# A change to a kernel

A Trainium2 kernel in raw Bass. Each change is traced through the code before it is run; then its result is given, and at the end why.

## The inputs

From the reference program:

~~~python
D_MODEL = 1024
BATCH = 1
SEQ = 256
DEPTH = 2
N_A = DEPTH // 2
N_B = DEPTH - N_A
CONV_W = 3
N_HEADS = 8
HEAD_DIM = D_MODEL // N_HEADS
BLOCK = 256
TOPK = 3
Q_CHUNK = 32
ROT_DIM = HEAD_DIM // 4
ROPE_THETA = 500000.0
MEM_LEN = 256
MEM_HEADS = 4
MEM_HEAD_DIM = D_MODEL // MEM_HEADS
D_FF = ((8 * D_MODEL + 3 * 256 - 1) // (3 * 256)) * 256
EPS = 1e-6
DEPTH_2 = 1
DN_HEADS = 8
DN_HEAD_DIM = 128
DN_WIDTH = DN_HEADS * DN_HEAD_DIM
CONV_K = 5
CHUNK = 64
MLA_HEADS = 8
Q_LORA = 512
KV_LORA = 256
NOPE_DIM = 128
ROPE_DIM = 64
V_DIM = 128
QK_DIM = NOPE_DIM + ROPE_DIM
MLA_WIDTH = MLA_HEADS * V_DIM
ROPE_THETA_2 = 10000.0
Q_BLOCK = 128
N_EXPERTS = 16
CAPACITY_FACTOR = 2
D_EXPERT = 1024
N_BRANCHES = 2
N_MOD = 6
IN_SPLITS = (3 * DN_WIDTH,
             DN_WIDTH,
             2 * DN_HEADS,
             2 * DN_HEADS,
             Q_LORA,
             KV_LORA,
             ROPE_DIM,
             N_BRANCHES * D_MODEL)
N_IN = sum(IN_SPLITS)
def setup_inputs(seed=0):
    out = dict(first_inputs(seed))
    for name, value in second_inputs(seed + 1).items():
        if name != "x":
            out[name + "_2"] = value
    return out
def setup_inputs(seed=0):
    import zlib
    import numpy as np
    out = dict(_drawn_inputs(seed))
    spreads = {}
    factors = {'norm_mem': 8.0,
     'norm_memkv': 8.0,
     'norm_ffn': 3.278,
     'norm_final': 2.714,
     'kv_norm': 8.0,
     'b_mod_2': 4.165,
     'g_mix_2': 5.612,
     'a_log_2': 2.745,
     'dn_o_gain_2': 8.0,
     'q_gain_2': 8.0,
     'w_uq_2': 3.131,
     'kv_gain_2': 8.0,
     'g_ffn_2': 5.005}
    for name, (base, spread) in spreads.items():
        noise = np.random.default_rng([zlib.crc32(name.encode()), seed]).standard_normal(out[name].shape)
        drawn = base * np.exp(spread * noise) if base else spread * noise
        out[name] = __import__('jax').numpy.asarray(drawn.astype(out[name].dtype))
    for name, factor in factors.items():
        out[name] = (out[name] * factor).astype(out[name].dtype)
    return out
~~~

## The kernel

This version passes the check below. Parts that the changes do not touch are left out, as marked.

~~~python
import math
import concourse.bass as bass
import numpy as np
from concourse import mybir
ALU = mybir.AluOpType
ACT = mybir.ActivationFunctionType
F32 = mybir.dt.float32
F32R = mybir.dt.float32r
I32 = mybir.dt.int32
AX_X = mybir.AxisListType.X
P = 128
EPS = 1e-6
# ... lines 13 to 16 left out
BANK = 512
SEQ = 256
D = 1024
KT = D // P
TT = SEQ // P
D_FF = 2816
FT = D_FF // P
ROT = 32
# ... lines 25 to 31 left out
N_EXP = 16
CAP = 2 * SEQ // N_EXP
# ... lines 34 to 38 left out
class Queue:
# ... lines 40 to 42 left out
    def do(self, fn, *after):
        self.n += 1
        def run(e):
            for sem, value in after:
                e.wait_ge(sem, value)
            fn(e).then_inc(self.sem, 1)
        self.ops.append(run)
        return (self.sem, self.n)
    def raw(self, fn):
        self.ops.append(fn)
# ... lines 53 to 59 left out
    def link_but_one(self, ins, last=False):
# ... lines 61 to 64 left out
def build(nc, A, out):
    sbuf_at = {}
    top = [0]
    def place(name, shape, dt, offset=None):
        size = 4 * int(np.prod(shape[1:]))
        if offset is None:
            offset = top[0]
            top[0] += (size + 31) // 32 * 32
        sbuf_at[name] = offset
        return nc.alloc_sbuf_tensor_at(name, list(shape), dt, offset=BASE + offset)
    BASE = (nc.sbuf_base + 63) // 64 * 64
    S = {n: nc.alloc_semaphore(n) for n in (
# ... lines 77 to 79 left out
    raw_in = [nc.alloc_semaphore(f"raw_in{s}") for s in range(RING)]
# ... lines 81 to 85 left out
    bank = [nc.alloc_psum_tensor(f"bank{b}", [P, BANK], F32) for b in range(8)]
    G = bank[:4]
    X = bank[4:]
    raw = [place(f"w_raw{s}", [P, CHUNK_W], F32) for s in range(RING)]
    whi = [place(f"w_hi{s}", [P, CHUNK_W], F32R) for s in range(RING)]
    wlo = [place(f"w_lo{s}", [P, CHUNK_W], F32R, offset=sbuf_at[f"w_raw{s}"]) for s in range(RING)]
    side = [place(f"w_mod{s}", [P, 2, D], F32) for s in range(RING)]
    ident = place("ident", [P, P], F32)
# ... lines 94 to 96 left out
    neg_half = place("neg_half", [P, 4], F32)
# ... lines 98 to 100 left out
    rope1 = place("rope1", [ROT, 2, SEQ], F32)
# ... lines 102 to 105 left out
    xn = place("xn", [P, TT, D], F32)
# ... lines 107 to 115 left out
        bank = 0
# ... lines 117 to 120 left out
        return (S["act_evac"], st.evac_a)
    def dve_evacs():
        return (S["dve_evac"], st.evac_v)
    bank_free = [[] for _ in range(4)]
    def finish(rows_done):
        stored = nc.alloc_semaphore("stored")
# ... lines 127 to 133 stand in the diff
            e.wait_ge(stored, 16 * TT)
        sp.raw(store)
        with nc.Block() as block:
            for engine, queue in ((block.tensor, pe), (block.scalar, act), (block.vector, dve),
                                  (block.gpsimd, pool), (block.sync, sp)):
                def run(e, queue=queue):
                    for op in queue.ops:
                        op(e)
                engine(run)
# ... lines 143 to 155 left out
        (dst, src), = parts
# ... lines 157 to 161 left out
    def load_chunks(n, source, base, beside=None):
        def run(e):
            def one(c, u):
                slot = (base + u) % RING
                m = base + c
                e.wait_ge(S["chunk_used"], m + 1)
                for dst, src in halves(source(c, raw[slot])):
                    e.dma_start(dst, src).then_inc(raw_in[slot], 16)
                if beside and c in beside:
                    beside[c](e)
            if beside:
                for c in range(n):
                    one(c, c % RING)
            else:
                loop(e, n, one)
        sp.raw(run)
    def hi_split(e, m, slot):
# ... lines 179 to 181 left out
        e.activation(whi[slot][:, 0:w], raw[slot][:, 0:w], ACT.Copy).then_inc(S["hi_ready"], 1)
# ... lines 183 to 191 left out
    def gemm(n, source, pe_chunk, act_chunk=None, dve_chunk=None, ready=(), act_ready=(),
# ... lines 193 to 200 left out
        st.bank = (b0 + n) % RING
        by_dve = dve_chunk is not None and banks_of != "act"
        evac, e0 = (S["dve_evac"], ev) if by_dve else (S["act_evac"], ea)
        free = [list(bank_free[(b0 + c) % RING]) for c in range(RING)]
        for c in range(max(0, n - RING), n):
            bank_free[(b0 + c) % RING] = [(evac, e0 + c + 1)]
# ... lines 207 to 231 left out
        def runner(split, chunk, waits, sem, evbase, links, chain):
            def run(e):
                def one(c, u):
                    splits(e, c, u, split)
                    if chunk is not None:
                        if isinstance(c, int) and c == 0:
                            for s_, v_ in waits:
                                e.wait_ge(s_, v_)
                        e.wait_ge(S["chunk_used"], RING + base + c + 1)
                        ch = Chain(e, chain[0], chain[1] + c * links)
                        chunk(e, c, (u + b0) % RING, ch).then_inc(sem, 1)
                        assert ch.k == links, (ch.k, links)
                if chunk is not None and n >= 2 * RING:
                    for s_, v_ in waits:
                        e.wait_ge(s_, v_)
                loop(e, n, one)
            return run
# ... lines 249 to 259 left out
    def chunk_in_parts(source, parts, bk=None, act_chunk=None, dve_chunk=None, act_ready=(), dve_ready=(), dve_links=0, by_dve=False):
        base, ea, ev, slot = st.n, st.evac_a, st.evac_v, st.n % RING
        bk = st.bank if bk is None else bk
# ... lines 263 to 266 left out
        st.bank = (bk + 1) % RING
        free = list(bank_free[bk])
        bank_free[bk] = [(S["dve_evac"], ev + 1) if by_dve else (S["act_evac"], ea + 1)]
# ... lines 270 to 314 left out
    def fm_chunk(bh, bl, width=256, kts=KT):
        def chunk(e, c, u, slot):
            for f in range(width // P):
                dst = G[u][:, f * SEQ:(f + 1) * SEQ]
                for k in range(kts):
                    if f == 0:
                        wait_tile(e, k)
                    lo, hi_ = k * width + f * P, k * width + (f + 1) * P
                    e.matmul(dst, whi[slot][:, lo:hi_], bh[:, k, :], start=(k == 0), stop=False)
                    e.matmul(dst, whi[slot][:, lo:hi_], bl[:, k, :], start=False, stop=False)
                    ins = e.matmul(dst, wlo[slot][:, lo:hi_], bh[:, k, :], start=False,
                                   stop=(k == kts - 1))
            return ins
        return chunk
    def tm_chunk(bh, bl, width=256, kts=KT):
        def chunk(e, c, u, slot):
            for t in range(TT):
                dst = G[u][:, t * width:(t + 1) * width]
                for k in range(kts):
                    if t == 0:
                        wait_tile(e, k)
                    xs = slice(t * P, (t + 1) * P)
                    w0, w1 = whi[slot][:, k * width:(k + 1) * width], wlo[slot][:, k * width:(k + 1) * width]
                    e.matmul(dst, bh[:, k, xs], w0, start=(k == 0), stop=False)
                    e.matmul(dst, bh[:, k, xs], w1, start=False, stop=False)
                    ins = e.matmul(dst, bl[:, k, xs], w0, start=False, stop=(k == kts - 1))
            return ins
# ... lines 342 to 366 left out
    def copy_tm(dst, width=256, first=0):
# ... lines 368 to 370 left out
    def add_tm(dst, width=256):
        def chunk(e, c, u, ch):
            d = dst[:, :, bass.ds(c * width, width)]
            return e.tensor_tensor(d, d, G[u][:, :].rearrange("p (t n) -> p t n", t=TT), ALU.add)
# ... lines 375 to 379 left out
    for n_, k_ in VROWS:
# ... lines 381 to 387 left out
    misc = nc.alloc_semaphore("vectors_in")
    mix_in = nc.alloc_semaphore("first_gain_in")
    x_in = nc.alloc_semaphore("x_in")
    pos_in = nc.alloc_semaphore("positions_in")
# ... lines 392 to 399 left out
    def load_vectors(e):
        for n_, k_ in VROWS[1:]:
# ... lines 402 to 410 left out
        for j, nm in enumerate(("positions", "positions_2")):
            e.dma_start(pos_i[:, j, :], A[nm].broadcast_to((ROPE_2, SEQ))).then_inc(pos_in, 16)
    MISC = (misc, 16 * (len(VROWS) + 4))
    t_ones = pool.do(lambda e: e.memset(ones[:, :], 1.0))
    t_nh = pool.do(lambda e: e.memset(neg_half[:, :], -0.5))
# ... lines 416 to 422 left out
    for sw, n_ in ((swap1, ROT), (swap2, ROPE_2)):
# ... lines 424 to 430 left out
    for n_ in range(4):
        dve.raw(lambda e, n_=n_: e.memset(small[:, 164 + n_:165 + n_], 0.0).then_inc(S["chunk_used"], 1))
    act.do(lambda e: e.activation(small[:, 160:161], neg_half[:, 0:1], ACT.Square), t_nh)
    for n_ in range(4):
        dve.raw(lambda e, n_=n_: e.memset(small[:, 179 + n_:180 + n_], 0.0).then_inc(S["act_evac"], 1))
        dve.raw(lambda e, n_=n_: e.memset(small[:, 168 + n_:169 + n_], 0.0).then_inc(S["dve_evac"], 1))
        dve.raw(lambda e, n_=n_: e.memset(small[:, 172 + n_:173 + n_], 0.0).then_inc(S["lo_ready"], 1))
# ... lines 438 to 441 left out
    def rstd_rows(src, ready, width, half=None, by_act=False):
# ... lines 443 to 448 left out
        b_ = act.do(lambda e: e.activation(xn[:, 1, 0:width], src[:, 1, :], ACT.Square,
                                           accum_out=ss[:, 1:2]), *(half or ready))
# ... lines 451 to 479 left out
    def split_features(toks, gain, bias, free, also=(), into=None, behind=None, whole=None):
# ... lines 481 to 513 left out
    def norm_to_features(src, ready, gain, bias, free, vector=None, whole=None):
# ... lines 515 to 518 left out
        return split_features(turn_rows(xn, rows), gain, bias, free, whole=whole)
    def attention(heads, kts, scale, score, v, pbuf, ptbuf, ready, causal=None, free=(), vector=None, beside=None):
# ... lines 521 to 530 left out
        def softmax(h, ts):
# ... lines 532 to 546 left out
            for t_ in range(TT):
                te = act.do(lambda e, t_=t_: e.activation(
                    p3[:, t_, :], src[:, t_, :], ACT.Exp, bias=nb[:, t_:t_ + 1], scale=scale,
                    accum_out=den[:, t_:t_ + 1]), t, *wfree)
# ... lines 551 to 633 left out
    mod_used = nc.alloc_semaphore("mod_used")
    side_in = [nc.alloc_semaphore(f"mod_in{s}") for s in range(RING)]
# ... lines 636 to 639 left out
        n_ = MOD_ORDER.index(v_)
# ... lines 641 to 647 left out
        n_ = MOD_ORDER.index(v_)
        free = list(bank_free[3]) + [t_cw] if j == 0 else []
# ... lines 650 to 668 left out
    mem_in = nc.alloc_semaphore("mem_in")
# ... lines 670 to 672 left out
    for t_ in range(TT):
# ... lines 674 to 714 left out
    for j, dst in enumerate((bpair[:, 0:8], bpair[:, 8:16], xgain)):
        dve.do(lambda e, j=j, dst=dst: e.tensor_copy(dst.rearrange("p (c h) -> p c h", h=2), by_pair[:, j, :, :]))
# ... lines 717 to 751 left out
    for j, (tab, n_) in enumerate(((rope1, ROT), (rope2, ROPE_2))):
# ... lines 753 to 774 left out
    def ffn(l, prepare=None, between=None, after_bank=None):
# ... lines 776 to 781 left out
        ta = act_evacs()
# ... lines 783 to 801 left out
        for b in DOWN_BANKS:
            t_, hf = b // 2, b % 2
# ... lines 804 to 812 left out
    down_bank = nc.alloc_semaphore("down_bank")
    down_n = {"n": 0}
    def down(n, source, beside, held):
        n0 = down_n["n"]
        down_n["n"] += 4
        free = [list(w) for w in bank_free]
        all_gated = dve_evacs()
        def chunk(e, c, u, slot):
            if c == 1:
                e.wait_ge(*all_gated)
            last = c == n - 1
            for kb in ([(kk, b) for b in DOWN_BANKS for kk in range(2)] if last else
                       [(kk, b) for kk in range(2) for b in DOWN_BANKS]):
                kk, b = kb
                if c == 0 and kk == 0:
                    for w in free[b]:
                        e.wait_ge(*w)
                k = 2 * c + kk
                for t_ in (b // 2,):
                    for hf in (b % 2,):
                        dst = G[2 * t_ + hf][:, :]
                        w0 = whi[slot][:, kk * D + hf * BANK:kk * D + (hf + 1) * BANK]
                        w1 = wlo[slot][:, kk * D + hf * BANK:kk * D + (hf + 1) * BANK]
                        xh, xl = a_hi[:, k, t_ * P:(t_ + 1) * P], a_lo[:, k, t_ * P:(t_ + 1) * P]
                        e.matmul(dst, xh, w0, start=(k == 0), stop=False)
                        e.matmul(dst, xh, w1, start=False, stop=False)
                        ins = e.matmul(dst, xl, w0, start=False, stop=(k == 2 * n - 1))
                if last and kk == 1 and b != DOWN_BANKS[-1]:
                    ins.then_inc(down_bank, 1)
            return ins
# ... lines 843 to 846 left out
    def gemm_straight(n, source, chunk, beside, held=0):
        base = st.n
        load_chunks(n, source, base, beside)
        def run_pe(e):
            for c in range(n):
                e.wait_ge(S["hi_ready"], base + c + 1)
                e.wait_ge(S["lo_ready"], RING + base + c + 1)
                chunk(e, c, c % RING, (base + c) % RING).then_inc(S["chunk_used"], 1)
        pe.raw(run_pe)
        def ahead(split, n):
            def run(e):
                loop(e, n, lambda c, u: split(e, base + c + AHEAD, (base + u + AHEAD) % RING))
# ... lines 859 to 882 left out
    tx, tx1, _ = ffn(0)
# ... lines 884 to 910 left out
    gt = place("gt", [P, 2, D], F32, offset=F0)
# ... lines 912 to 918 left out
    gt_in, gfin_in = nc.alloc_semaphore("gt_in"), nc.alloc_semaphore("gfin_in")
    def load_late(e):
        for w in mem_done:
            e.wait_ge(*w)
        for j, v_ in enumerate((2, 5)):
            e.dma_start(gtb[:, j, :], A["b_mod_2"][:, v_ * D:(v_ + 1) * D].broadcast_to((P, D))).then_inc(gt_in, 16)
        e.dma_start(gfin[:, :], A["norm_final"].rearrange("(a d) -> a d", a=1).broadcast_to((P, D))).then_inc(gfin_in, 16)
        for j, nm in enumerate(("a_log_2", "dt_bias_2")):
            e.dma_start(dtb[:, j, :], A[nm].rearrange("a b c -> a (b c)").broadcast_to((P, 16))).then_inc(gfin_in, 16)
    act.raw(load_late)
    def modulation_prepare():
        after = [all_used(), dve_evacs()]
# ... lines 931 to 999 left out
    dve.raw(lambda e, m=st.n + AHEAD - 1: lo_split(e, m, m % RING))
    for t_ in range(TT):
# ... lines 1002 to 1052 left out
    conv_silu = nc.alloc_semaphore("conv_silu")
    class Conv:
# ... lines 1055 to 1067 left out
        def chunk(self, c, in_parts=False):
            if c == 0:
                for b in range(2):
                    for o_ in (0, SEQ + 2):
                        self.tz = dve.do(lambda e, b=b, o_=o_: e.memset(pad[:, b, :, o_:o_ + 2], 0.0), *self.free)
            self.padded[c] = (S["act_evac"], st.evac_a + 1)
            self.turned[c] = (S["dve_evac"], st.evac_v + 1)
            if c:
                Conv.silus += 1
                self.silu[c - 1] = (conv_silu, Conv.silus)
            def act_pad(e, c_, u, ch):
                if c:
                    self.silu_of(e, c - 1)
                if c >= 2:
                    e.wait_ge(*self.turned[c - 2])
                return e.activation(pad[:, c % 2, :, 2:2 + SEQ], G[u][:, :].rearrange("p (k t) -> p k t", k=2), ACT.Copy)
            def dve_conv(e, c_, u, ch):
                e.wait_ge(*self.padded[c])
                if c >= 2:
                    e.wait_ge(*self.silu[c - 2])
                for w in range(CONV2):
                    for f in range(2):
                        k = (c // 2) * 8 + self.h0 + (c % 2) * 2 + f
                        y = cy[:, c % 2, f, :]
                        src = pad[:, c % 2, f, w:w + SEQ]
                        ins = (e.tensor_scalar(y, src, w5col(w, k), None, ALU.mult) if w == 0 else
                               e.scalar_tensor_tensor(out=y, in0=src, scalar=w5col(w, k), in1=y, op0=ALU.mult, op1=ALU.add))
                        if (w, f) != (CONV2 - 1, 1):
                            ch.link_but_one(ins, last=(w == CONV2 - 1))
                return ins
            if in_parts:
                return chunk_in_parts(self.source(c), [fm_part(h_hi, h_lo, f) for f in range(2)], act_chunk=act_pad,
                                      dve_chunk=dve_conv, dve_links=9, dve_ready=[self.tz])
            gemm(1, self.source(c), fm_chunk(h_hi, h_lo), act_chunk=act_pad, dve_chunk=dve_conv, dve_links=9, banks_of="act",
                 act_ready=[self.tz, *self.free] if c == 0 else [], dve_ready=[self.tz])
# ... lines 1103 to 1113 left out
        dst = slot[:, 0:KT * 96].rearrange("p (k n) -> p k n", k=KT)
# ... lines 1115 to 1121 left out
        for t_ in range(TT):
# ... lines 1123 to 1135 left out
    for j, (k0, k1) in enumerate(((0, 4), (4, 6))):
# ... lines 1137 to 1143 left out
        for k in range(k0, k1):
            g_ = col("q_gain_2", k) if j == 0 else col("kv_gain_2", k - 4)
# ... lines 1146 to 1182 left out
        for t_ in range(TT):
# ... lines 1184 to 1216 left out
        cs = slice(64 * b, 64 * b + 64)
        pool.do(lambda e, b=b, cs=cs: e.memset(blk[cs, cs], 1.0), t)
        pool.do(lambda e, b=b, cs=cs: e.memset(hal[cs, b, :], 1.0), t)
        t2 = pool.do(lambda e, b=b, cs=cs: e.memset(tri[cs, :, cs], 1.0), t)
        pool.do(lambda e, cs=cs: e.affine_select(out=id64[cs, :], in_=id64[cs, :], compare_op=ALU.not_equal,
                                                 fill=1.0, base=0, pattern=[[-1, CH]], channel_multiplier=1), t2)
        pool.do(lambda e, cs=cs: e.affine_select(out=tri[cs, 0, cs], in_=tri[cs, 0, cs], compare_op=ALU.is_ge,
                                                 fill=0.0, base=0, pattern=[[1, CH]], channel_multiplier=-1), t2)
        pool.do(lambda e, cs=cs: e.affine_select(out=tri[cs, 1, cs], in_=tri[cs, 1, cs], compare_op=ALU.is_ge,
                                                 fill=0.0, base=0, pattern=[[-1, CH]], channel_multiplier=1), t2)
# ... lines 1227 to 1273 left out
        bk = G[st.bank]
        w = [t1, t_masks, *bank_free[st.bank]]
        for t_ in range(TT):
# ... lines 1277 to 1288 left out
        bank_free[st.bank] = [t2, t3]
# ... lines 1290 to 1294 left out
        for kind, g_ in enumerate((be, eg)):
# ... lines 1296 to 1309 left out
    class Group:
# ... lines 1311 to 1389 left out
        def masks(self, bk, bfree, *free):
# ... lines 1391 to 1393 left out
            for n_, other in enumerate((kf, qf)):
                w = [self.t_unit, *bfree[n_]]
                for t_ in range(TT):
                    for h in range(4):
                        for b in range(2):
                            cs = slice(t_ * P + 64 * b, t_ * P + 64 * b + 64)
                            o_ = t_ * 256 + h * 64
# ... lines 1401 to 1408 left out
            for t_ in range(TT):
# ... lines 1410 to 1415 left out
                t_T = dve.do(lambda e, t_=t_: e.tensor_tensor(f4(Tm, t_), idb, f4(Tm, t_), ALU.subtract), t2)
# ... lines 1417 to 1427 left out
        def inverse(self, bk, bfree, turn_bank, hooks, scaled_free, *free):
# ... lines 1429 to 1470 left out
            def scaled_keys(turned, t_):
                from_, store, b, tp = turned[t_]
# ... lines 1473 to 1480 left out
            def scaled_values(turned, t_):
                from_, store, b, tp = turned[t_]
# ... lines 1483 to 1513 left out
        def recur(self, bk, bfree, *free):
# ... lines 1515 to 1519 left out
            t_s, t_out, t_k, t_o = [t_T], [t_T, *free], None, None
            t_in = [t for b in range(3) for t in bfree[b]]
            o_done = []
            for step in range(4):
                way = [(d_, *place_of(d_, step)) for d_ in range(2)]
                dst = early[:, step, :, :] if step < 2 else o_late[step - 2][:, :, :]
                if step:
# ... lines 1527 to 1538 left out
                    if step < 3:
                        for d_, t_, b, cs, tok_ in way:
                            for h in range(4):
                                g_ = t_ * 16 + d_ * 8 + h0 + h
                                t_dec = act.do(lambda e, d_=d_, h=h, b=b, g_=g_: e.activation(
                                    Sst[:, d_ * 4 + h, :], Sst[:, d_ * 4 + h, :], ACT.Copy, scale=glb[:, b, g_:g_ + 1]), tk, tq)
                    t_k = dve.do(lambda e, step=step: e.tensor_tensor(rr[:, :, :], w3(0), bc4(steps[:, 0, step, h0:h0 + 4]), ALU.mult),
                                 tk, t_T, gate_t["steps"], *free)
                    t_r = dve.do(lambda e, step=step: e.tensor_tensor(rr[:, :, :], vb[:, step, :, :], rr[:, :, :], ALU.subtract), t_k, t_vb)
                    t_o = dve.do(lambda e, dst=dst, step=step: e.tensor_tensor(dst, w3(1), bc4(steps[:, 1, step, h0:h0 + 4]), ALU.mult),
# ... lines 1549 to 1553 left out
                for h in range(4):
                    for d_, t_, b, cs, tok_ in way:
                        r_ = rr[cs, h, :] if step else vb[cs, 0, h, :]
                        tv = pe.do(lambda e, h=h, cs=cs, d_=d_, t_=t_, r_=r_: e.matmul(
# ... lines 1558 to 1603 left out
    def z_part(c, bk=None, pieces=2):
# ... lines 1605 to 1623 left out
        for _ in z_part(0):
# ... lines 1625 to 1631 left out
    def sig_tm(dst, func, first=0):
# ... lines 1633 to 1642 left out
    def mla_out(c):
        def chunk(e, c_, u, ch):
            cs = slice(c * 256, (c + 1) * 256)
            return e.tensor_tensor(merged[:, :, cs], G[u][:, :].rearrange("p (t n) -> p t n", t=TT), gat[:, :, cs], ALU.mult)
# ... lines 1647 to 1665 left out
    for _ in first_side:
# ... lines 1667 to 1670 left out
        st.bank = (b + 1) % RING
# ... lines 1672 to 1695 left out
        free = [group[0].t_T, group[0].t_vb, group[0].t_ks]
# ... lines 1697 to 1723 left out
    class OutNorm:
# ... lines 1725 to 1737 left out
        def lengths(self, by_act):
            sq_ = osq[self.grp]
            t = dve.do(lambda e: e.tensor_reduce(self.r0.rearrange("p (t h) -> p t h", t=TT), sq_[:, :, :, :], AX_X, ALU.add), self.t)
            t = dve.do(lambda e: e.tensor_scalar(self.r0, self.r0, 1.0 / P, EPS, ALU.mult, ALU.add), t)
# ... lines 1742 to 1744 left out
            else:
                self.tr = pool.do(lambda e: e.tensor_tensor(self.r1, self.r0, neg_half[:, 0:1].broadcast_to((P, 8)), ALU.pow),
                                  t, t_nh, pool_last())
        def scaled(self):
            rv = self.r1.rearrange("p (t h a) -> p t h a", t=TT, a=1)
            self.ts = {}
            for c in range(2):
                hs = slice(2 * c, 2 * c + 2)
                for t_ in range(TT):
                    self.ts[c] = dve.do(lambda e, hs=hs, t_=t_: e.tensor_tensor(
                        self.o[:, t_, hs, :], self.o[:, t_, hs, :], rv[:, t_, hs, :].broadcast_to((P, 2, P)), ALU.mult), self.tr, self.tz)
        def features(self, j, bk, *free):
            for kk in range(2):
                for t_ in range(TT):
                    tp = pe.do(lambda e, kk=kk, t_=t_: e.transpose(
                        bk[:, kk * SEQ + t_ * P:kk * SEQ + (t_ + 1) * P],
                        self.o[:, t_, 2 * j + kk, :], ident[:, :]), self.ts[j], *free)
# ... lines 1762 to 1766 left out
            th = act.do(lambda e: e.activation(hi, x3, ACT.Copy, scale=gain), tp)
# ... lines 1768 to 1772 left out
    def first_norm():
# ... lines 1774 to 1782 left out
        for j in range(2):
            b = st.bank
            st.bank = (b + 1) % RING
            bank_free[b] = [onorm[0].features(j, G[b], *bank_free[b])]
# ... lines 1787 to 1791 left out
    t_o = group[1].done
    onorm[1].squares(*t_o)
# ... lines 1794 to 1798 left out
    def dn_part(e, dst, slot, ks):
        for t in range(TT):
            xs = slice(t * P, (t + 1) * P)
# ... lines 1802 to 1819 left out
    dn_free = [list(bank_free[(st.bank + c) % RING]) for c in range(2)]
# ... lines 1821 to 1825 left out
    def merge(c):
        def chunk(e, c_, u, ch):
            if c:
                e.wait_ge(S["dve_evac"], ev_m + c)
            cs = slice(c * 256, (c + 1) * 256)
            ch.link(e.tensor_tensor(mt[:, c % 2, :, :], G[u][:, :].rearrange("p (t n) -> p t n", t=TT), ga[:, :, cs], ALU.mult))
            return e.tensor_tensor(merged[:, :, cs], merged[:, :, cs], mt[:, c % 2, :, :], ALU.add)
        return chunk
    def turn_columns(src, c, bk, *w):
        for kk in range(2):
            for t_ in range(TT):
                tp = pe.do(lambda e, kk=kk, t_=t_: e.transpose(
                    bk[:, kk * SEQ + t_ * P:kk * SEQ + (t_ + 1) * P],
                    src[:, t_, (2 * c + kk) * P:(2 * c + kk + 1) * P], ident[:, :]), *w)
# ... lines 1840 to 1842 left out
    def merged_features(c, t_in):
        tp = turn_columns(merged, c, X[c], t_in, xfree[c])
        x3 = X[c][:, :].rearrange("p (k t) -> p k t", k=2)
        dsl = slice(2 * c, 2 * c + 2)
        th = act.do(lambda e: e.activation(h_hi[:, dsl, :], x3, ACT.Copy), tp)
# ... lines 1848 to 1860 left out
    E, C = N_EXP, CAP
    NSLOT = 18
    first = st.n + 4
    ring_at = [sbuf_at[f"{n_}{(first + i) % RING}"] for i in range(RING) for n_ in ("w_raw", "w_hi")]
    wexp = [place(f"w_exp{i}", [P, 2, D], F32, offset=at)
            for i, at in enumerate((F0 + 24576, F0 + 32768, A0 + 16384, A0 + 24576, A0 + 32768, S0, S0 + 24576,
                                    S0 + 8192, S0 + 16384, *ring_at, XN))]
    e_in = [nc.alloc_semaphore(f"expert_in{s_}") for s_ in range(NSLOT)]
    def order():
        for x_ in range(E):
            for j in range(4):
                yield "w_gate_2", x_, j
            for j in range(4):
                yield "w_up_2", x_, j
            if x_:
                for j in range(4):
                    yield "w_down_2", x_ - 1, j
        for j in range(4):
            yield "w_down_2", E - 1, j
    def load_expert(e, n_):
        name, x_, j = list(order())[n_]
        e.dma_start(wexp[n_ % NSLOT][:, :, :],
                    A[name][0][x_][256 * j:256 * j + 256, :].rearrange("(p k) n -> p k n", k=2)).then_inc(e_in[n_ % NSLOT], 16)
# ... lines 1884 to 1886 left out
    rw_in = nc.alloc_semaphore("router_in")
    def early_experts(e):
        for w in t_o:
            e.wait_ge(*w)
        e.dma_start(rw[:, :, :], A["w_router_2"][0].rearrange("(k p) n -> p k n", p=P)).then_inc(rw_in, 16)
        for n_ in range(3):
            load_expert(e, n_)
    sp.raw(early_experts)
    def next_experts(c):
        def run(e):
            if c == 2:
                e.wait_ge(*t_gated)
            for n_ in ((3, 4), (5,), (6,))[c]:
                load_expert(e, n_)
        return {0: run} if c < 3 else None
    cE, m8, sm, iot = small[:, 64:80], small[0:E, 80:88], small[:, 88:96].rearrange("p (a t) -> p a t", a=4), small[:, 96:128]
    by_k = lambda v_: mcol[:, v_, :].rearrange("p (k a) -> p k a", a=1).broadcast_to((P, KT, E))
    xr = place("xr", [P, KT, SEQ], F32, offset=A0)
    jx = place("jx", [P, TT, D], F32, offset=A0 + 8192)
    cur = place("cur", [E, 2, SEQ], F32, offset=A0 + 40960)
    mk_ = place("mk_", [E, SEQ], F32, offset=A0 + 43008)
    zr = place("zr", [E, SEQ], F32, offset=A0 + 44032)
    t_z0r = pool.do(lambda e: e.memset(zr[:, :], 0.0), *t_o, pool_last())
    t_i = pool.do(lambda e: e.iota(iot, pattern=[[1, C]], base=1, channel_multiplier=0,
                                   allow_small_or_imprecise_dtypes=True), t_z0r)
    t = pool.do(lambda e: e.tensor_tensor(rwg[:, :, :], rw[:, :, :], by_k(2), ALU.mult), (rw_in, 16), *t_o, t_i)
    t_b = dve.do(lambda e: e.tensor_reduce(aff[:, 0, 0, :], rwg[:, :, :].rearrange("p k n -> p n k"), AX_X, ALU.add), t)
    t_rw = pool.do(lambda e: e.tensor_tensor(rwg[:, :, :], rw[:, :, :], by_k(3), ALU.mult), t_b)
    tp = pe.do(lambda e: e.matmul(X[0][:, 0:E], ones[:, :], aff[:, 0, 0, :], start=True, stop=True), t_b, xfree[0])
    t_cE = dve.do(lambda e: e.tensor_copy(cE, X[0][:, 0:E]), tp)
    xfree[0] = t_cE
    act.do(lambda e: e.activation(small[:, 177:178], neg_half[:, 0:1], ACT.Exp))
    def residual(c):
        def chunk(e, c_, u, ch):
            if c:
                e.wait_ge(S["dve_evac"], ev_r + c)
            cs = slice(c * 256, (c + 1) * 256)
            ch.link(e.tensor_tensor(mt[:, c % 2, :, :], G[u][:, :].rearrange("p (t n) -> p t n", t=TT),
                                    gt[:, 0:1, cs].broadcast_to((P, TT, 256)), ALU.mult))
            return e.tensor_tensor(x[:, :, cs], x[:, :, cs], mt[:, c % 2, :, :], ALU.add)
        return chunk
# ... lines 1928 to 1930 left out
    def row_squares(c, t_in):
        for t_ in range(TT):
            cs = slice(c * 256, (c + 1) * 256)
            if c < 3:
                t_sq.append(act.do(lambda e, t_=t_: e.activation(jx[:, t_, cs], x[:, t_, cs], ACT.Square,
                                                                 accum_out=ssq[:, t_, c:c + 1]), t_in, t_merged))
            else:
                t_sq.append(dve.do(lambda e, t_=t_: e.tensor_tensor_reduce(
                    out=jx[:, t_, cs], in0=x[:, t_, cs], in1=x[:, t_, cs], scale=1.0, scalar=0.0,
                    op0=ALU.mult, op1=ALU.add, accum_out=ssq[:, t_, c:c + 1]), t_in, t_merged))
    def raw_features(c, t_in):
        b = c % 2
# ... lines 1943 to 1948 stand in the diff
                tok = pe.do(lambda e, t_=t_, k=k: e.matmul(
                    X[2 + t_][:, 0:E], xr[:, k, t_ * P:(t_ + 1) * P], rwg[:, k, :],
                    start=(k == 0), stop=(k == KT - 1)), t_xr[c], t_rw, xfree[2 + t_])
        return tok
    for c in range(4):
        gemm(1, cols(A["w_out_2"][0], first=c * 256), tm_chunk(h_hi, h_lo), dve_chunk=residual(c), dve_links=1,
# ... lines 1955 to 1957 left out
            raw_features(c - 1, (S["dve_evac"], ev_r + c))
        if c > 1:
            router_part(c - 2)
    t_x1 = dve_evacs()
    row_squares(3, t_x1)
# ... lines 1963 to 1968 stand in the diff
    t_rs = pool.do(lambda e: e.tensor_tensor(rs, rq, neg_half[:, 0:2], ALU.pow), t, t_nh, pool_last())
    xeT = place("xeT", [P, KT, E * C], F32, offset=F0 + 8192)
    ye = place("ye", [P, E // 4, D], F32, offset=sbuf_at["h_hi"])
    Sa = place("Sa", [P, TT, E * C], F32R, offset=A0)
    SG = place("SG", [P, TT, E * C], F32, offset=A0 + 4096)
    GT = place("GT", [P, E // 4, SEQ], F32, offset=A0 + 8192)
    sg = [place(f"sg{j}", [P, KT * C], F32, offset=A0 + 12288 + 1024 * j) for j in range(2)]
    hx = [place(f"hx{j}", [P, KT * C], F32, offset=A0 + 14336 + 1024 * j) for j in range(2)]
    hT = [place(f"hT{j}", [P, 2, P], F32, offset=F0 + 41024 + 1024 * j) for j in range(2)]
    cap_free = [all_used(), t_x1]
    x_hi, x_lo = (buf[:, :, :].rearrange("p k t -> p (k t)").rearrange("p (t d) -> p t d", t=TT) for buf in (h_hi, h_lo))
    def rows_hi(t_):
        act.do(lambda e: e.activation(x_hi[:, t_, :], x[:, t_, :], ACT.Copy, scale=rs[:, t_:t_ + 1]), t_rs, all_used())
    def rows_lo(t_):
        tn = act.do(lambda e: e.activation(xn[:, t_, :], x[:, t_, :], ACT.Copy, scale=rs[:, t_:t_ + 1]), t_rs)
        return pool.do(lambda e: e.tensor_tensor(x_lo[:, t_, :], xn[:, t_, :], x_hi[:, t_, :].bitcast(F32), ALU.subtract), tn)
    rows_hi(0)
    t_rows = {}
    l3 = lambda t_: X[2 + t_][:, 0:E]
    col3 = lambda v_: v_.rearrange("p (t a) -> p t a", a=1).broadcast_to((P, TT, E))
    a0, a1 = aff[:, 0, :, :], aff[:, 1, :, :]
    for t_ in range(TT):
# ... lines 1991 to 1996 left out
    t_rows[0] = rows_lo(0)
    rows_hi(1)
    t_rows[1] = rows_lo(1)
    t = dve.do(lambda e: e.tensor_reduce(sm[:, 1, :], a0, AX_X, ALU.add), t)
    t = dve.do(lambda e: e.reciprocal(sm[:, 2, :], sm[:, 1, :]), t)
# ... lines 2002 to 2007 stand in the diff
        a_, b_ = r_ % 2, (r_ + 1) % 2
        t = dve.do(lambda e, a_=a_: e.max(m8, cur[:, a_, :]), t)
        t = dve.do(lambda e, a_=a_, b_=b_: e.match_replace(cur[:, b_, :], m8, cur[:, a_, :], -1.0), t)
    ps = cur[:, 1, :]
    t = dve.do(lambda e: e.tensor_scalar(mk_[:, :], cur[:, 0, :], 0.0, None, ALU.is_lt), t)
    t = dve.do(lambda e: e.tensor_tensor_scan(ps, mk_[:, :], zr[:, :], 0.0, ALU.add, ALU.add), t, t_z0r)
# ... lines 2014 to 2019 stand in the diff
    t_S = {}
    for t_ in range(TT):
        t_S[t_] = dve.do(lambda e, t_=t_: e.tensor_tensor(
            e4(Sa, t_), iot.rearrange("p (a c) -> p a c", a=1).broadcast_to((P, E, C)),
            a1[:, t_, :].rearrange("p (e a) -> p e a", a=1).broadcast_to((P, E, C)), ALU.is_equal), t, t_i, *cap_free)
# ... lines 2025 to 2031 stand in the diff
            tp = pe.do(lambda e, b=b, k=k, t_=t_, part=part, n_=n_: e.matmul(
                G[b][:, :], part[:, t_, (k // 2) * 256:(k // 2 + 1) * 256].rearrange("p (q h) -> p h q", h=2)[:, k % 2, :], Sa[:, t_, :],
                start=(n_ == 0), stop=(n_ == 3)), t_S[t_], t_rows[t_], *bank_free[b])
# ... lines 2035 to 2048 stand in the diff
        for n_ in range(7, NCH):
            if n_ == 7:
                e.wait_ge(*t_merged)
            elif 9 <= n_ < 17:
                e.wait_ge(S["chunk_used"], RING + first - 4 + (n_ - 9) // 2 + 1)
            elif n_ == 17:
                e.wait_ge(*t_rows[1])
            elif n_ >= NSLOT:
# ... lines 2057 to 2090 stand in the diff
                e.wait_ge(e_hT, x_)
            else:
                e.wait_ge(e_gates, 2)
            for c in range(2):
# ... lines 2095 to 2100 stand in the diff
                    ins = e.transpose((XD, XT)[g_ // 2][:, o_:o_ + P], SG[:, t_, g_ * P:(g_ + 1) * P], ident[:, :])
            ins.then_inc(e_gates, 1)
        def residual_in():
            for t_ in range(TT):
# ... lines 2105 to 2113 stand in the diff
            gate_up(x_)
            if x_ == 0:
                turn_gates()
            else:
                down(x_ - 1)
            turn_hidden(x_)
# ... lines 2120 to 2123 left out
        down(E - 1)
        group_out(E // 4 - 1)
    pe.raw(pe_experts)
    gf2 = place("gf2b", [P, D], F32, offset=A0)
    g2_in = nc.alloc_semaphore("g_final_in")
    def load_g2(e):
        for w in done_before:
            e.wait_ge(*w)
        e.dma_start(gf2[:, :], A["g_final_2"].rearrange("(a d) -> a d", a=1).broadcast_to((P, D))).then_inc(g2_in, 16)
    act.raw(load_g2)
    def act_experts(e):
        for w in done_before:
            e.wait_ge(*w)
        def silu(x_):
            e.wait_ge(*used("w_up_2", x_, 3))
            if x_ >= 2:
                e.wait_ge(e_hid, x_ - 1)
            e.activation(sg[x_ % 2][:, :], XG[x_ % 2][:, 0:W4], ACT.Silu).then_inc(e_silu, 1)
        def hidden_T(x_):
            e.wait_ge(e_turned, x_ + 1)
            if x_ >= 2:
                e.wait_ge(*used("w_down_2", x_ - 2, 3))
            e.activation(hT[x_ % 2][:, :, :], XT[:, 0:W4].rearrange("p (c q) -> p c q", c=2), ACT.Copy).then_inc(e_hT, 1)
        for x_ in range(E):
            silu(x_)
            if x_ == 0:
                e.wait_ge(e_gates, 1)
                for b in range(2):
                    ins = e.activation(GT[:, 2 * b:2 * b + 2, :], (XD, XT)[b][:, :].rearrange("p (g t) -> p g t", g=2), ACT.Copy)
                ins.then_inc(e_gates, 1)
            hidden_T(x_)
    act.raw(act_experts)
    def dve_experts(e):
        for w in done_before:
            e.wait_ge(*w)
        def hidden(x_):
            e.wait_ge(e_silu, x_ + 1)
            if x_ >= 2:
                e.wait_ge(e_turned, x_ - 1)
# ... lines 2163 to 2172 stand in the diff
                y(x_ - 1)
        y(E - 1)
# ... lines 2175 to 2199 stand in the diff
    f1 = np.float32(THETA_1) ** (-np.arange(0, ROT, 2, dtype=np.float32) / np.float32(ROT))
    f2 = np.float32(THETA_2) ** (-np.arange(ROPE_2 // 2, dtype=np.float32) / np.float32(ROPE_2 // 2))
    inv[:, 0] = np.tile(f1, 4)
    inv[:, 1] = np.tile(f2, 2)
    return {"inv_freq": inv}
def kernel(**inputs):
# ... lines 2206 to 2217 left out
~~~

## The check

Each version is built for the chip and then run in the instruction-level simulator with its race detector on. The run must end, and the outputs must be finite and agree with the reference within bounds. A version can fail by a data race, a semaphore race, a deadlock, NaN or inf, wrong values, a read of memory that it has not written, or a refusal by the build. The simulator fills memory that was never written with NaN and refuses most reads of bytes that still belong to an earlier tile.

## Change 1, to the kernel above

~~~diff
--- before.py
+++ after.py
@@ -127,7 +127,8 @@
         waits = [all_used(), dve_evacs(), act_evacs(), (S["pool_done"], pool.n)]
         def store(e):
             for t_ in range(TT):
-                e.wait_ge(*rows_done[t_])
+                for w in rows_done[t_]:
+                    e.wait_ge(*w)
                 e.dma_start(out[0][t_ * P:(t_ + 1) * P, :], x[:, t_, :]).then_inc(stored, 16)
             for w in waits:
                 e.wait_ge(*w)
@@ -1943,6 +1944,19 @@
         tp = turn_columns(x, c, X[b], t_in, xfree[b])
         t_xr[c] = xfree[b] = act.do(lambda e: e.activation(
             xr[:, 2 * c:2 * c + 2, :], X[b][:, :].rearrange("p (k t) -> p k t", k=2), ACT.Copy), tp, t_merged)
+    warm = place("warm", [P, 384], F32R, offset=sbuf_at["rope1"])
+    t_warm = act.do(lambda e: e.activation(warm[:, :].rearrange("p (a j) -> p a j", a=3),
+                                           ident[:, :].rearrange("p (a j) -> p a j", a=1).broadcast_to((P, 3, P)), ACT.Copy), *t_o)
+    def unread(e, bk, n):
+        for _ in range(n):
+            e.matmul(bk[:, 0:384], warm[:, 0:P], warm[:, :], start=True, stop=True)
+    def unread_in_G(n, *free):
+        waits = [t_warm, *free, *bank_free[3]]
+        def run(e):
+            for w in waits:
+                e.wait_ge(*w)
+            unread(e, G[3], n)
+        pe.raw(run)
     def router_part(c):
         for t_ in range(TT):
             for k in (2 * c, 2 * c + 1):
@@ -1963,6 +1977,7 @@
     raw_features(3, t_x1)
     router_part(2)
     t_log = router_part(3)
+    unread_in_G(5)
     rs, rq = small[:, 136:138], small[:, 138:140]
     t = dve.do(lambda e: e.tensor_reduce(rq, ssq, AX_X, ALU.add), *t_sq)
     t = dve.do(lambda e: e.tensor_scalar(rq, rq, 1.0 / D, EPS, ALU.mult, ALU.add), t)
@@ -2002,6 +2017,7 @@
     t_aff = dve.do(lambda e: e.tensor_tensor(a0, a0, col3(sm[:, 2, :]), ALU.mult), t)
     for t_ in range(TT):
         tp = pe.do(lambda e, t_=t_: e.transpose(X[1][0:E, t_ * P:(t_ + 1) * P], a0[:, t_, :], ident[:, :]), t_aff, xfree[1])
+    unread_in_G(17)
     t = dve.do(lambda e: e.tensor_copy(cur[:, 0, :], X[1][0:E, 0:SEQ]), tp, *cap_free)
     xfree[1] = t
     for r_ in range(C // 8):
@@ -2014,6 +2030,7 @@
     t = dve.do(lambda e: e.tensor_tensor(ps, ps, mk_[:, :], ALU.mult), t)
     for t_ in range(TT):
         tp = pe.do(lambda e, t_=t_: e.transpose(X[0][:, t_ * E:(t_ + 1) * E], ps[:, t_ * P:(t_ + 1) * P], ident[0:E, 0:E]), t, xfree[0])
+    unread_in_G(3)
     t = dve.do(lambda e: e.tensor_copy(a1, X[0][:, 0:TT * E].rearrange("p (t n) -> p t n", t=TT)), tp)
     xfree[0] = t
     e4 = lambda buf, t_: buf[:, t_, :].rearrange("p (e c) -> p e c", e=E)
@@ -2025,7 +2042,27 @@
     for t_ in range(TT):
         t_SG = dve.do(lambda e, t_=t_: e.tensor_tensor(
             e4(SG, t_), e4(Sa, t_).bitcast(F32), a0[:, t_, :].rearrange("p (e a) -> p e a", a=1).broadcast_to((P, E, C)), ALU.mult), t_S[t_])
+    e_used, e_silu, e_hid, e_turned, e_hT, e_yev, e_gates, e_out = (nc.alloc_semaphore(n_) for n_ in (
+        "expert_chunk_used", "expert_silu", "expert_hidden", "expert_turned", "expert_hidden_T",
+        "expert_y_dve", "gates_turned", "expert_group_out"))
+    XG, XD, XT = X[0:2], X[2], X[3]
+    chunk_at = {key: n_ for n_, key in enumerate(order())}
+    W4 = D // 4
+    def expert_chunk(e, name, x_, j, dst, lhs):
+        n_ = chunk_at[name, x_, j]
+        e.wait_ge(e_in[n_ % NSLOT], 16 * (n_ // NSLOT + 1))
+        for kk in range(2):
+            for c in range(4):
+                ins = e.matmul(dst[32 * c:32 * c + 32, :], lhs(2 * j + kk),
+                               wexp[n_ % NSLOT][:, kk, c * W4:(c + 1) * W4],
+                               start=(j == 0 and kk == 0), stop=(j == 3 and kk == 1))
+        ins.then_inc(e_used, 1)
     xe_at = {}
+    def first_gate(j):
+        def run(e):
+            e.wait_ge(*xe_at[2 * j + 1])
+            expert_chunk(e, "w_gate_2", 0, j, XG[0][:, 0:W4], lambda k: xeT[:, k, 0:C])
+        pe.raw(run)
     for k in range(KT):
         b = k % 4
         for n_, (t_, part) in enumerate((t_, part) for t_ in range(TT) for part in (x_hi, x_lo)):
@@ -2035,14 +2072,12 @@
         xe_at[k] = act.do(lambda e, b=b, k=k: e.activation(xeT[:, k, :], G[b][:, :], ACT.Identity,
                                                            bias=xbias[:, k:k + 1], scale=xgain[:, k:k + 1]), tp, *cap_free)
         bank_free[b] = [xe_at[k]]
+        if k in (2, 4, 6):
+            first_gate(k // 2 - 1)
+    first_gate(3)
     done_before = [(S["pe_done"], pe.n), (S["act_done"], act.n), (S["dve_done"], dve.n), act_evacs(), dve_evacs()]
     act.do(lambda e: e.activation(small[:, 178:179], neg_half[:, 0:1], ACT.Silu))
     NCH = 12 * E
-    e_used, e_silu, e_hid, e_turned, e_hT, e_yev, e_gates, e_out = (nc.alloc_semaphore(n_) for n_ in (
-        "expert_chunk_used", "expert_silu", "expert_hidden", "expert_turned", "expert_hidden_T",
-        "expert_y_dve", "gates_turned", "expert_group_out"))
-    XG, XD, XT = X[0:2], X[2], X[3]
-    chunk_at = {key: n_ for n_, key in enumerate(order())}
     def used(name, x_, j):
         return (e_used, chunk_at[name, x_, j] + 1)
     def sp_experts(e):
@@ -2057,34 +2092,31 @@
                 e.wait_ge(e_used, n_ - NSLOT + 1)
             load_expert(e, n_)
     sp.raw(sp_experts)
-    W4 = D // 4
     def pe_experts(e):
-        e.wait_ge(*t_SG)
-        def chunk(name, x_, j, dst, lhs):
-            n_ = chunk_at[name, x_, j]
-            if n_ < 4:
-                e.wait_ge(*xe_at[2 * j + 1])
-            e.wait_ge(e_in[n_ % NSLOT], 16 * (n_ // NSLOT + 1))
-            for kk in range(2):
-                for c in range(4):
-                    ins = e.matmul(dst[32 * c:32 * c + 32, :], lhs(2 * j + kk),
-                                   wexp[n_ % NSLOT][:, kk, c * W4:(c + 1) * W4],
-                                   start=(j == 0 and kk == 0), stop=(j == 3 and kk == 1))
-            ins.then_inc(e_used, 1)
         def gate_up(x_):
             if x_ >= 2:
                 e.wait_ge(e_hid, x_ - 1)
             for name, o_ in (("w_gate_2", 0), ("w_up_2", W4)):
                 for j in range(4):
-                    chunk(name, x_, j, XG[x_ % 2][:, o_:o_ + W4], lambda k: xeT[:, k, x_ * C:(x_ + 1) * C])
+                    if x_ == 0 and o_ == 0:
+                        continue
+                    expert_chunk(e, name, x_, j, XG[x_ % 2][:, o_:o_ + W4], lambda k: xeT[:, k, x_ * C:(x_ + 1) * C])
+                    if x_ == E - 1:
+                        unread(e, XG[E % 2], 4)
         def down(x_):
             e.wait_ge(e_hT, x_ + 1)
-            if x_:
+            if x_ == E - 1:
+                into = XG[E % 2]
+            elif x_:
                 e.wait_ge(e_yev, x_)
+                into = XD
             else:
                 e.wait_ge(e_gates, 2)
+                into = XD
             for j in range(4):
-                chunk("w_down_2", x_, j, XD[:, 0:W4], lambda k: hT[x_ % 2][:, k % 2, (k // 2) * C:(k // 2 + 1) * C])
+                expert_chunk(e, "w_down_2", x_, j, into[:, 0:W4], lambda k: hT[x_ % 2][:, k % 2, (k // 2) * C:(k // 2 + 1) * C])
+                if x_ == E - 1:
+                    unread(e, XT, (0, 2, 5, 6)[j])
         def turn_hidden(x_):
             e.wait_ge(e_hid, x_ + 1)
             if x_:
@@ -2095,6 +2127,7 @@
                 ins = e.transpose(XT[:, c * P:(c + 1) * P], hx[x_ % 2][:, :].rearrange("p (q h) -> p h q", h=2)[:, c, :], ident[:, :])
             ins.then_inc(e_turned, 1)
         def turn_gates():
+            e.wait_ge(*t_SG)
             for g_ in range(E // 4):
                 for t_ in range(TT):
                     o_ = (g_ % 2) * SEQ + t_ * P
@@ -2105,9 +2138,9 @@
                 for hf in range(2):
                     e.matmul(G[2 * t_ + hf][:, :], ident[:, :], x[:, t_, hf * BANK:(hf + 1) * BANK], start=True, stop=False)
         def group_out(g_):
-            e.wait_ge(e_yev, 4 * g_ + 4)
-            for t_ in range(TT):
-                for hf in range(2):
+            for hf in range(2):
+                e.wait_ge(e_yev, 4 * g_ + 4 + (hf if g_ == E // 4 - 1 else 0))
+                for t_ in range(TT):
                     e.matmul(G[2 * t_ + hf][:, :], GT[:, g_, t_ * P:(t_ + 1) * P], ye[:, g_, hf * BANK:(hf + 1) * BANK],
                              start=False, stop=(g_ == E // 4 - 1)).then_inc(e_out, 1)
         for x_ in range(E):
@@ -2163,10 +2196,12 @@
             e.tensor_tensor(hx[x_ % 2][:, :], sg[x_ % 2][:, :], XG[x_ % 2][:, W4:2 * W4], ALU.mult).then_inc(e_hid, 1)
         def y(x_):
             e.wait_ge(*used("w_down_2", x_, 3))
+            from_ = XG[E % 2] if x_ == E - 1 else XD
             for c in range(4):
                 ins = e.tensor_tensor(ye[32 * (x_ % 4):32 * (x_ % 4) + 32, x_ // 4, c * W4:(c + 1) * W4],
-                                      XD[32 * c:32 * c + 32, 0:W4], gt[32 * c:32 * c + 32, 1, c * W4:(c + 1) * W4], ALU.mult)
-            ins.then_inc(e_yev, 1)
+                                      from_[32 * c:32 * c + 32, 0:W4], gt[32 * c:32 * c + 32, 1, c * W4:(c + 1) * W4], ALU.mult)
+                if c == 3 or (c == 1 and x_ == E - 1):
+                    ins.then_inc(e_yev, 1)
         for x_ in range(E):
             hidden(x_)
             if x_:
@@ -2175,25 +2210,26 @@
     dve.raw(dve_experts)
     outs = E // 4 * 4
     msq, rstd = small[:, 128:132], small[:, 136:138]
-    rows_done = []
-    for t_ in range(TT):
-        for hf in range(2):
-            cs = slice(hf * BANK, (hf + 1) * BANK)
-            t = act.do(lambda e, t_=t_, hf=hf, cs=cs: e.activation(
-                xn[:, t_, cs], G[2 * t_ + hf][:, :], ACT.Square, scale=D ** -0.5, accum_out=msq[:, 2 * t_ + hf:2 * t_ + hf + 1]),
-                (e_out, outs - 4 + 2 * t_ + hf + 1))
-        t = dve.do(lambda e, t_=t_: e.scalar_tensor_tensor(
-            out=rstd[:, t_:t_ + 1], in0=msq[:, 2 * t_:2 * t_ + 1], scalar=EPS, in1=msq[:, 2 * t_ + 1:2 * t_ + 2],
-            op0=ALU.add, op1=ALU.add), t)
-        t = pool.do(lambda e, t_=t_: e.tensor_tensor(rstd[:, t_:t_ + 1], rstd[:, t_:t_ + 1], neg_half[:, 0:1], ALU.pow), t, t_nh)
-        rows_done.append(t)
-    for t_ in range(TT):
-        for hf in range(2):
-            cs = slice(hf * BANK, (hf + 1) * BANK)
-            t = dve.do(lambda e, t_=t_, hf=hf, cs=cs: e.scalar_tensor_tensor(
-                out=x[:, t_, cs], in0=G[2 * t_ + hf][:, :], scalar=rstd[:, t_:t_ + 1], in1=gf2[:, cs],
-                op0=ALU.mult, op1=ALU.mult), rows_done[t_], (g2_in, 16))
-        rows_done[t_] = t
+    inv_rms, gained_rows, squared = {}, {}, {}
+    for n_, (hf, t_) in enumerate((hf, t_) for hf in range(2) for t_ in range(TT)):
+        cs = slice(hf * BANK, (hf + 1) * BANK)
+        summed = (e_out, outs - 4 + n_ + 1)
+        squared[t_] = act.do(lambda e, t_=t_, hf=hf, cs=cs: e.activation(
+            xn[:, t_, cs], G[2 * t_ + hf][:, :], ACT.Square, scale=D ** -0.5, accum_out=msq[:, 2 * t_ + hf:2 * t_ + hf + 1]), summed)
+        if hf:
+            t = dve.do(lambda e, t_=t_: e.scalar_tensor_tensor(
+                out=rstd[:, t_:t_ + 1], in0=msq[:, 2 * t_:2 * t_ + 1], scalar=EPS, in1=msq[:, 2 * t_ + 1:2 * t_ + 2],
+                op0=ALU.add, op1=ALU.add), squared[t_])
+            inv_rms[t_] = pool.do(lambda e, t_=t_: e.tensor_tensor(rstd[:, t_:t_ + 1], rstd[:, t_:t_ + 1], neg_half[:, 0:1], ALU.pow), t, t_nh)
+        if n_ < 3:
+            gained_rows[t_, hf] = dve.do(lambda e, t_=t_, hf=hf, cs=cs: e.tensor_tensor(
+                x[:, t_, cs], G[2 * t_ + hf][:, :], gf2[:, cs], ALU.mult), squared[t_], (g2_in, 16))
+    c1 = slice(BANK, 2 * BANK)
+    rows_done = [[act.do(lambda e, t_=t_: e.activation(x[:, t_, 0:BANK], x[:, t_, 0:BANK], ACT.Copy, scale=rstd[:, t_:t_ + 1]),
+                         inv_rms[t_], gained_rows[t_, 0])] for t_ in range(TT)]
+    rows_done[0].append(dve.do(lambda e: e.tensor_scalar(x[:, 0, c1], x[:, 0, c1], rstd[:, 0:1], None, ALU.mult), inv_rms[0], gained_rows[0, 1]))
+    rows_done[1].append(dve.do(lambda e: e.scalar_tensor_tensor(out=x[:, 1, c1], in0=G[3][:, :], scalar=rstd[:, 1:2], in1=gf2[:, c1],
+                                                                op0=ALU.mult, op1=ALU.mult), inv_rms[1], (g2_in, 16)))
     return finish(rows_done)
 def constants():
     inv = np.zeros((ROPE_2, 2), np.float32)
~~~

### Trace

1. The hunks in order.
   - `finish`: `rows_done[t_]` becomes a list of waits.
   - New `warm` [128, 384] F32R at `sbuf_at["rope1"]`, an ACT copy `t_warm`, `unread`, and `unread_in_G` into `G[3]`.
   - Calls `unread_in_G(5)`, `(17)`, `(3)`.
   - Semaphores, `XG/XD/XT`, `chunk_at`, `W4` move up; `expert_chunk` and `first_gate` put expert 0's gate chunks among the `xeT` matmuls (bank `X[0]`).
   - `pe_experts`: the `t_SG` wait moves to `turn_gates`; `unread` into `XG[0]` and `XT` for expert 15; `down(15)` goes to `XG[0]`.
   - `group_out` becomes half-major; `y(15)` raises `e_yev` twice.
   - Tail: squares, gain and rstd reordered over `G[0..3]`, `msq`, `rstd`, `x`.

2. `warm`: `place("rope1", [ROT, 2, SEQ], F32)` takes 4·2·256 = 2048 bytes per partition, and `warm` needs 4·384 = 1536. It fits. Is `rope1` still read? It is the width-`ROT` table, built together with `rope2`. Its readers are in left-out lines, but `t_warm` waits `*t_o`, the end of the second group's recurrence. Later printed placements use F0, A0, S0, XN, `h_hi` and the ring, none named at `rope1`. The numeric bases are left out, so this rests on the names.

3. Legality of `unread`: stationary `warm[:, 0:P]` is 128×128 and moving is 128×384, both F32R written by an ACT Copy into an F32R tile. Output is 384 fp32, or 1536 bytes of one 2 KiB bank. `ident` broadcast to (P, 3, P) matches the `p (a j) -> p a j` view with a=3. Every partition and column of `warm` is written, and `unread_in_G` waits `t_warm` first. The later `unread` calls follow on the same PE queue.

4. `G[3]` users: `waits = [t_warm, *free, *bank_free[3]]` is read at trace time. After the four `residual` gemms it holds the evacuation of whatever last used bank 3. Does an unread write meet a reader? The next `G[3]` writer is the k=3 `xeT` group, on PE. Per the Trainium skill's TensorE page, matmuls start and complete in program order, and that group opens with `start=(n_ == 0)`. No ACT or DVE read of `G[3]` lies between. Closed.

5. Can `pe.raw` upset counts? `raw` appends without changing `n`, and `unread` increments nothing. `done_before`'s `pe.n` still counts only `do` operations.

6. `first_gate`: after k=2 comes j=0 waiting `xe_at[1]`; after k=4, j=1 waiting `xe_at[3]`; after k=6, j=2 waiting `xe_at[5]`; after the loop, j=3 waiting `xe_at[7]`. Reads are `xeT[:, 2j..2j+1, 0:32]`. The ACT queue is FIFO, so waiting the odd k covers the even one. Each waited key is already set when its closure runs.

7. Is `X[0]` free then? Its last reader is the DVE copy to `a1`, whose token `t` is waited by `t_S`, and the `xeT` matmuls wait `t_S[t_]` earlier on PE. So the read is finished. The gate group stays open in `X[0]` while `xeT` groups run in `G` banks, so neither clears the other's written bits. The up group's `start` comes after all four gate chunks.

8. Can `first_gate` hang? It waits `e_in` for chunks 0 to 3. `early_experts` loads 0–2 and `next_experts(0)` loads 3 and 4, both on SP before `sp_experts`. Neither depends on these PE instructions. ACT produces the `xe_at[2j+1]` that `first_gate(j)` waits for from matmuls queued before it on PE. `e_used` rises 1 to 4 in `order()`'s first four entries, so `used(...)` stays right.

9. The removed `e.wait_ge(*t_SG)` guarded `SG`. Only `turn_gates` reads `SG`, and it now waits. Did the old start cover anything else? `residual_in` writes `G[0..3]`, read by ACT as `xe_at[4..7]`; `first_gate(3)` waits `xe_at[7]`, so these are done. `X[2]`/`X[3]` logits were read by DVE before `t_S`. Nothing is left uncovered.

10. `sp_experts` with earlier `e_used`: n=18 refills slot 0 at `e_used >= 1`, when chunk 0's matmuls are done. SP has by then passed n=17, which waits `t_rows[1]`. The slot is free.

11. `unread(e, XG[E % 2], 4)` at x=15 writes `X[0]` columns 0–383, while `gate_up(15)` itself waits only `e_hid >= 14`. Could expert 14's values in `XG[0]` still be unread? `turn_hidden(14)` runs earlier on PE and waits `e_hid >= 15`; `hidden(14)` waits `e_silu >= 15`. Both ACT and DVE reads of `XG[0]` are finished. Expert 15 reads `XG[1]`, another bank.

12. `down(15)` writes `XG[0][:, 0:256]` in four 32-partition pieces, each opened by `start` at j=0, kk=0, so the junk is overwritten. It needs no `e_yev` wait because `XD` is not touched. `unread` into `XT` with counts 0, 2, 5, 6: `XT` was last read by ACT in `hidden_T(15)`, and `down(15)` waits `e_hT >= 16`. Closed. `y(15)` reads `XG[0]` after `used("w_down_2", 15, 3)`; later PE writes are in `XT` and `G`.

13. `e_yev`: y(0) to y(14) give 15; y(15) gives 16 after c=1 and 17 after c=3. `group_out(3)` waits 16 for hf=0, which reads `ye` columns 0–511, exactly c=0 and 1; then 17 for hf=1. DVE is strict FIFO, so c=0 is done with c=1. Columns 512–1023 being written meanwhile are other bytes. Earlier groups wait 4, 8, 12 as before.

14. `e_out`: 4 groups × 4 = 16 = `outs`. The last group's order is G[0], G[2], G[1], G[3], giving 13, 14, 15, 16. The tail's n_ = 0..3 maps to (hf,t) = (0,0), (0,1), (1,0), (1,1) and waits 13 to 16 for `G[2*t_+hf]`. They match.

15. Tail banks: could ACT and DVE meet in one? Each gain multiply waits `squared[t_]` of its own bank, so ACT has left it: G[0], G[2], G[1]. `G[3]` is read by DVE after `inv_rms[1]`, which follows `squared[1]`, by then the hf=1 square. PE's later matmuls are in other banks.

16. Tail values: `squared[t_]` at hf=1 is a later ACT count than hf=0, so both `msq` columns have landed when rstd is summed. Row 0 half 0, row 1 half 0 and row 0 half 1 become G·gain, then ·rstd; row 1 half 1 does both at once. All four quarters are scaled once. Writes to `x` follow `e_out >= 13`, after PE's residual reads. In-place ACT and DVE scales wait both the pool and `gained_rows`.

17. Queue cycle in the tail? DVE: g00, g10, sum0, g01, sum1, scale, last. ACT: four squares, two copies. Pool: pow0, pow1. Every wait points to an earlier-satisfied item. `rows_done[t_]` holds two tokens per row, and `store` waits both before its DMA.

18. No fault follows from the printed lines. The riskiest new access is the junk write into `XG[0]` during expert 15's gate and up; `turn_hidden(14)`'s `e.wait_ge(e_hid, x_ + 1)` closes it. The remaining doubt is the reuse of `rope1`, whose readers are left out. The forecast is a pass.

Verdict before the run: it passes the check (chance of passing: 88 in 100).

### Result

The version passed the check. It also gave the right result on a Trainium2 chip.

## Why change 1 passed

A near version failed with a data race:

~~~text
PsumBankConflict: PSUM bank conflict (core 0): DVE READ(bank0) and the earlier Activation READ(bank0) both use PSUM bank 0, partitions 0-31, and nothing orders them: the earlier instruction is Activation instruction #753 and engine DVE is only synchronized with Activation instructions through #752.
Prior Instruction I-14836 : ACT Activation wait:S[expert_group_out]>=13 out=[dt.float32@xn_78_set:[[2048, 128], [1, 512]], dt.float32@small_68_set+128:[[192, 128], [1, 1]]] in=[dt.float32@bank0_set:[[512, 128], [1, 512]], 0, 0.03125, 0] func=ActivationFunctionType.Square  update:S[act_done]++1
[cut]
~~~

From that version to this one:

~~~diff
--- before.py
+++ after.py
@@ -2217,6 +2217,4 @@
         squared[t_] = act.do(lambda e, t_=t_, hf=hf, cs=cs: e.activation(
             xn[:, t_, cs], G[2 * t_ + hf][:, :], ACT.Square, scale=D ** -0.5, accum_out=msq[:, 2 * t_ + hf:2 * t_ + hf + 1]), summed)
-        gained_rows[t_, hf] = dve.do(lambda e, t_=t_, hf=hf, cs=cs: e.tensor_tensor(
-            x[:, t_, cs], G[2 * t_ + hf][:, :], gf2[:, cs], ALU.mult), summed, (g2_in, 16))
         if hf:
             t = dve.do(lambda e, t_=t_: e.scalar_tensor_tensor(
@@ -2224,11 +2222,13 @@
                 op0=ALU.add, op1=ALU.add), squared[t_])
             inv_rms[t_] = pool.do(lambda e, t_=t_: e.tensor_tensor(rstd[:, t_:t_ + 1], rstd[:, t_:t_ + 1], neg_half[:, 0:1], ALU.pow), t, t_nh)
-    rows_done = []
-    for t_ in range(TT):
-        ta = act.do(lambda e, t_=t_: e.activation(x[:, t_, 0:BANK], x[:, t_, 0:BANK], ACT.Copy, scale=rstd[:, t_:t_ + 1]),
-                    inv_rms[t_], gained_rows[t_, 0])
-        tv = dve.do(lambda e, t_=t_: e.tensor_scalar(x[:, t_, BANK:2 * BANK], x[:, t_, BANK:2 * BANK], rstd[:, t_:t_ + 1], None, ALU.mult),
-                    inv_rms[t_], gained_rows[t_, 1])
-        rows_done.append([ta, tv])
+        if n_ < 3:
+            gained_rows[t_, hf] = dve.do(lambda e, t_=t_, hf=hf, cs=cs: e.tensor_tensor(
+                x[:, t_, cs], G[2 * t_ + hf][:, :], gf2[:, cs], ALU.mult), squared[t_], (g2_in, 16))
+    c1 = slice(BANK, 2 * BANK)
+    rows_done = [[act.do(lambda e, t_=t_: e.activation(x[:, t_, 0:BANK], x[:, t_, 0:BANK], ACT.Copy, scale=rstd[:, t_:t_ + 1]),
+                         inv_rms[t_], gained_rows[t_, 0])] for t_ in range(TT)]
+    rows_done[0].append(dve.do(lambda e: e.tensor_scalar(x[:, 0, c1], x[:, 0, c1], rstd[:, 0:1], None, ALU.mult), inv_rms[0], gained_rows[0, 1]))
+    rows_done[1].append(dve.do(lambda e: e.scalar_tensor_tensor(out=x[:, 1, c1], in0=G[3][:, :], scalar=rstd[:, 1:2], in1=gf2[:, c1],
+                                                                op0=ALU.mult, op1=ALU.mult), inv_rms[1], (g2_in, 16)))
     return finish(rows_done)
 def constants():
~~~

The easiest place to break is the tail, where ACT squares a PSUM bank and DVE multiplies the same bank by `gf2`. Both only read `G`, and `xn` and `x` are different destinations, so it looks as if no ordering is needed.

The rule comes from the message and from the Trainium skill's PSUM page: two engines must not use one bank and 32-partition quadrant at once, two reads included.

The near version gave the multiply only `summed, (g2_in, 16)`, so `e_out >= 13` released ACT and DVE on bank 0 together. The message names I-14836, the ACT Square waiting `S[expert_group_out]>=13` on `bank0`. DVE was synchronized with ACT only through #752, one short of #753. The DVE instruction is cut; likely it is the `t_` = 0, `hf` = 0 multiply.

This version waits `squared[t_], (g2_in, 16)`, the token of the Square that has just read that bank. It does so for `G[0]`, `G[2]` and `G[1]`. For `G[3]` the DVE read waits `inv_rms[1]`, which follows the sum that waits the second-half `squared[1]`, the Square of `G[3]`. On the PE side, `e_out` 13 to 16 fall on `G[0]`, `G[2]`, `G[1]`, `G[3]`, in the loop's order.

The trace in hindsight. The forecast was right. Step 15 decided it: it names the bank shared by ACT and DVE and the `squared[t_]` wait, the very line the near version lacked. Step 18 ranks the junk write into `XG[0]` as riskiest instead; the near run points to the tail.

Step 2 rested on the left-out readers of `rope1`, and step 9 partly on the left-out lines that use the router logits. The pass settles both for the simulator; the right result on the chip is one further run, not a proof of every schedule there.

To carry over. When a change lets a second engine read a PSUM bank straight after its matmul, check that it waits for the other engine's read of that bank and not only for the matmul, since two reads of one bank and quadrant also conflict.
